# A change to a kernel

A Trainium2 kernel in raw Bass. Each change is traced through the code before it is run; then its result is given, and at the end why.

## The inputs

From the reference program:

~~~python
D_MODEL = 1024
BATCH = 1
SEQ = 512
DEPTH = 1
CHUNK = 64
N_META = 16
Q_BLOCK = 128
HEAD_DIM = 64
N_HEADS_FOX = 8
N_HEADS_SB = 8
WIDTH_FOX = N_HEADS_FOX * HEAD_DIM
WIDTH_SB = N_HEADS_SB * HEAD_DIM
D_FF = 2816
CONV_WIDTH = 3
EPS = 1e-6
SPLIT_SIZES = (WIDTH_FOX, WIDTH_FOX, WIDTH_FOX, N_HEADS_FOX,
               WIDTH_SB, WIDTH_SB, WIDTH_SB, D_MODEL, D_MODEL)
PROJ_WIDTH = sum(SPLIT_SIZES)
SPLIT_POINTS = tuple(sum(SPLIT_SIZES[:i + 1]) for i in range(len(SPLIT_SIZES) - 1))
PLE_DIM = 256
GLA_HEADS = 4
GLA_DK = 128
GLA_DV = 256
GLA_LOWRANK = 16
GLA_TAU = 16.0
GLA_CHUNK = 64
DSA_HEADS = 8
DSA_LATENT = 128
IDX_HEADS = 8
IDX_DIM = 64
TOPK_MAX = 256
REL_BUCKETS = 32
REL_MAX_DIST = 128
IN_SIZES = (
    GLA_HEADS * GLA_DK,
    GLA_HEADS * GLA_DK,
    GLA_HEADS * GLA_DV,
    GLA_HEADS * GLA_DV,
    GLA_LOWRANK,
    DSA_HEADS * DSA_LATENT,
    DSA_LATENT,
    IDX_HEADS * IDX_DIM,
    IDX_DIM,
    IDX_HEADS,
    2 * D_MODEL,
)
def setup_inputs(seed=0):
    out = dict(first_inputs(seed))
    for name, value in second_inputs(seed + 1).items():
        if name != "x":
            out[name + "_2"] = value
    return out
def setup_inputs(seed=0):
    import zlib
    import numpy as np
    out = dict(_drawn_inputs(seed))
    spreads = {}
    factors = {'conv_b': 3.174,
     'ffn1_norm_2': 4.269,
     'mix_norm_2': 2.676,
     'gla_alpha_b_2': 7.122,
     'gla_out_norm_2': 6.235,
     'ckv_norm_2': 8.0,
     'ffn2_norm_2': 5.075,
     'ple_norm_2': 8.0}
    for name, (base, spread) in spreads.items():
        noise = np.random.default_rng([zlib.crc32(name.encode()), seed]).standard_normal(out[name].shape)
        drawn = base * np.exp(spread * noise) if base else spread * noise
        out[name] = __import__('jax').numpy.asarray(drawn.astype(out[name].dtype))
    for name, factor in factors.items():
        out[name] = (out[name] * factor).astype(out[name].dtype)
    return out
~~~

## The kernel

This version passes the check below. Parts that the changes do not touch are left out, as marked.

~~~python
import math
from contextlib import ExitStack
import numpy as np
import concourse.bass as bass
from concourse import mybir
F32 = mybir.dt.float32
F32R = mybir.dt.float32r
I32 = mybir.dt.int32
ALU = mybir.AluOpType
ACT = mybir.ActivationFunctionType
AX = mybir.AxisListType
P = 128
D = 1024
KC = D // P
META = 16
SEQ = 512
T1 = SEQ + META
HALF = T1 // 2
BANK = 512
FF = 2816
FC = FF // P
# ... lines 22 to 29 left out
U_O = U_GATES + 8
U_WOUT = U_O + 4
U_UP = U_WOUT + 4
U_DOWN = U_UP + FC
U_END1 = U_DOWN + FC // 2
U_F1I = U_END1
U_F1O = U_F1I + FC
U_GQK = U_F1O + FC // 2
# ... lines 38 to 45 left out
U_DSAO = U_MG2 + 4
U_MIXO = U_DSAO + 4
U_F2I = U_MIXO + 4
# ... lines 49 to 52 left out
(G_PRE, G_MIX, G_FFN, G_POST, G_F1, G_MIX2, G_GLA, G_F2, G_PLE, G_FIN) = range(0, 80, 8)
# ... lines 54 to 58 left out
C_N = C_BF + 1
# ... lines 60 to 62 left out
    def up(self, ins):
        ins.then_inc(self.sem, 1)
        self.n += 1
        return self.n
    def wait(self, value=None):
        self.eng.wait_ge(self.sem, self.turn + (self.n if value is None else value))
    def enter(self, turns_done, per_turn):
        self.first, self.per = self.n, per_turn
# ... lines 71 to 76 left out
    cut = [tiles[:, :, s:s + P] for s in starts]
    both = [np.stack(cut[i:i + 2]) for i in range(0, len(cut), 2)]
# ... lines 79 to 135 left out
def build(nc, wstream, h0, fw, cvec, alpha_w, rel_bias, p2, ident_c, masks_c, gmask_c, onehot_c, out):
    n_units = wstream.shape[0]
    with ExitStack() as ctx:
        signals = {}
        def sig(name):
            if name not in signals:
                signals[name] = ctx.enter_context(nc.semaphore(name))
            return signals[name]
        place = {"at": 16512}
        def at(name, shape, dt=F32, offset=None):
            size = int(np.prod(shape[1:])) * 4
            if offset is None:
                offset = place["at"]
                place["at"] += (size + 31) // 32 * 32
            return nc.alloc_sbuf_tensor_at(name, list(shape), dt, offset=offset)
# ... lines 151 to 155 left out
        xhi = at("xhi", [P, KC, T1], F32R)
        xlo = at("xlo", [P, KC, T1], F32R)
        arena = place["at"]
# ... lines 159 to 162 left out
        cv = at("cv", [P, C_N])
# ... lines 164 to 167 left out
        temp = place["at"]
# ... lines 169 to 174 left out
        one_col = small[:, 0:1]
        neg_col = small[:, 1:2]
        eps_col = small[:, 2:3]
        ps = ctx.enter_context(nc.psum_tensor("ps", [P, 8 * BANK], F32))
        regions = ps[:].rearrange("p (r c) -> p r c", c=2 * BANK)
        LO = BANK - HALF
        def chunks1(b, n=2):
            return regions[:, 2 * b:2 * b + n, LO:LO + T1]
        def bank(i, n=1):
            return ps[:, i * BANK:(i + n) * BANK]
# ... lines 185 to 206 left out
        att = temp + 4 * T1 + 64
# ... lines 208 to 212 left out
        nident_r = at("nident_r", [P, P], F32R, offset=att + 16 * T1 + 5632)
        fox_p = [at(f"fox_p{i}", [P, T1], offset=gates_at + 4 * T1 * (11 + i)) for i in range(4)]
        assert 4 * T1 + 64 + 16 * T1 + 6144 <= room, room
# ... lines 216 to 221 stand in the diff
        mix = at("mix", [P, KC, SEQ], offset=x_at)
        x2hi = at("x2hi", [P, KC, SEQ], F32R, offset=x_at)
        x2lo = at("x2lo", [P, KC, SEQ], F32R, offset=x_at + 4 * KC * SEQ)
        sq = [at(f"sq{i}", [P, T1], offset=temp + 4 * T1 * i) for i in range(2)]
        nt = [at(f"nt{i}", [P, T1], offset=temp + 4 * T1 * (2 + i)) for i in range(3)]
        sq_sum = at("sq_sum", [P, T1], offset=temp + 4 * T1 * 8)
        root = [at(f"root{i}", [P, T1], offset=temp + 4 * T1 * (5 + i)) for i in range(3)]
        hhi = at("hhi", [P, FC, SEQ], F32R, offset=arena)
        hlo = at("hlo", [P, FC, SEQ], F32R, offset=arena + 4 * FC * SEQ)
# ... lines 231 to 236 stand in the diff
        outb = [at(f"outb{i}", [P, D], offset=arena + 4 * KC * SEQ + 4096 * i) for i in range(4)]
        assert room >= 19008, room
# ... lines 239 to 278 left out
        myh = at("myh", [P, 8, SEQ], F32R, offset=arena + 49152)
        myl = at("myl", [P, 8, SEQ], F32R, offset=arena + 65536)
        dt_ = [at(f"dt{i}", [P, 2, SEQ], offset=temp + 4096 * i) for i in range(2)]
# ... lines 282 to 300 left out
        SBI = [None]
# ... lines 302 to 337 left out
            return bank(4 + x)[:, 0:P * (FOX[n][1] + 1)]
        def fox_item(n, x):
# ... lines 340 to 345 stand in the diff
            return slice(64 * x, 64 * x + 64)
        def sb_width(n):
            return BANK if SBI[n] is not None else 5 * 64
        def stick_places(n, to):
# ... lines 350 to 356 left out
            every = to[:, c, 0:SEQ].rearrange("p (a b) -> p a b", b=2 * P)[:, :, 0:P]
# ... lines 358 to 368 left out
        def norm_places(n):
            T, at_ = NORMS[n]
            if T == T1:
                scale = regions[:, at_, LO:LO + T1]
                return scale, [slice(0, HALF), slice(HALF, T1)]
            return bank(at_), [slice(0, SEQ)]
# ... lines 375 to 383 stand in the diff
            sp.dma_start(cv[:], cvec).then_inc(sig("gains_in"), 16)
# ... lines 385 to 397 left out
        def _(pool):
# ... lines 399 to 413 left out
            with pool.Fori(1, n_units // 2) as i:
                for b in range(2):
# ... lines 416 to 418 left out
                    low_part(b, 3).then_inc(sig("lo_done"), 1)
# ... lines 420 to 426 stand in the diff
        def _(act):
# ... lines 428 to 434 left out
            def hi_of(u):
                if u < n_units:
                    weights_hi(u % 2, u // 2, u < 2)
            def rsqrt_of(total, share):
# ... lines 439 to 441 left out
                nc.scalar.activation(y, total, ACT.Ln, bias=eps_col, scale=share).then_inc(sig("log_done"), 1)
                act.wait_ge(sig("log_done"), n + 1)
                nc.scalar.activation(y, y, ACT.Exp, scale=-0.5).then_inc(sig("root_done"), 1)
# ... lines 445 to 478 stand in the diff
                rsqrt_of(norm_places(n)[0], 1.0 / D)
# ... lines 480 to 612 left out
            for m in range(8):
# ... lines 614 to 619 left out
                act.wait_ge(sig("y_sum"), m + 1)
# ... lines 621 to 629 stand in the diff
                act.wait_ge(sig("gate_ready"), i + (done + 1))
                if not first:
                    act.wait_ge(sig("prod"), i + done)
                return func(i)
            def conv_gate(i):
                nc.scalar.activation(gact[:], cg[:], ACT.Gelu_apprx_tanh).then_inc(sig("gate_act"), 1)
            def hidden_hi(i, unit0, done):
                b = (unit0 + 1) % 2
# ... lines 638 to 652 stand in the diff
                def silu(i):
                    nc.scalar.activation(gact[:], cg[:], ACT.Silu).then_inc(sig("gate_act"), 1)
                hi_of(unit0 + 2)
                hi_of(unit0 + 3)
                folded_root(n)
                act.wait_ge(sig("gate_ready"), done + 1)
                silu(0)
                act.wait_ge(sig("prod"), done + 1)
                nc.scalar.copy(hhi[:, 0:2, :], cvl[:]).then_inc(sig("hid_hi"), 1)
                with act.Fori(1, FC // 2) as i:
                    hidden_act(i, False, unit0, done, silu)
                    hidden_hi(i, unit0, done)
                for u in range(unit0 + FC, unit0 + FC + FC // 2 - 1):
                    hi_of(u + 2)
            swiglu(U_F1I, 1, 4)
            squares(hview, SEQ, lambda k: act.wait_ge(sig("down_evac"), KC + k + 1), U_GQK + 1)
            act.wait_ge(sig("unit_done"), U_GQK)
            act.dma_start(bucket[:], onehot_c).then_inc(sig("aux_in"), 16)
            act.dma_start(relb[:], rel_bias).then_inc(sig("aux_in"), 16)
            act.dma_start(aw[:], alpha_w).then_inc(sig("aux_in"), 16)
            act.dma_start(ga_m[:].bitcast(mybir.dt.int32), gmask_c[:, 0:P]).then_inc(sig("aux_in"), 16)
            act.dma_start(gb_m[:].bitcast(mybir.dt.int32), gmask_c[:, P:7 * P // 4]).then_inc(sig("aux_in"), 16)
            split_x(1, x2hi, SEQ)
            def in_order(u):
                act.wait_ge(sig("unit_done"), u + 1)
                if u > U_GQK:
                    act.wait_ge(sig("evac2"), u - U_GQK)
            def side_out(u0, c, dst, src, func, scale=1.0):
# ... lines 681 to 787 left out
            for n in range(ND + 3):
# ... lines 789 to 801 left out
                if 0 <= m < ND:
# ... lines 803 to 816 stand in the diff
            raw_x(G_PLE, "down_evac", lambda k: 2 * KC + k + 1)
            hi_of(U_PLEG + 1)
# ... lines 819 to 828 left out
            nc.scalar.preload_act_table_set("natural_log_exp_and_others")
# ... lines 830 to 836 stand in the diff
                                     ).then_inc(sig("fin_ready"), 1)
            act.wait_ge(sig("total_done"), 9)
# ... lines 839 to 845 left out
        def _(dve):
# ... lines 847 to 849 left out
            def add_square(n, k):
# ... lines 851 to 857 stand in the diff
                n = roots[0]
# ... lines 859 to 873 left out
                step.wait()
                return y
            def norm():
# ... lines 877 to 896 stand in the diff
                return vec.tensor_tensor(dst, pair(src), scale, ALU.mult)
            def make_x(view, gain, T, base, xh=xhi, xl=xlo):
                scale = norm()
                for k in range(KC + 1):
                    if k < KC:
                        if k >= 3:
                            dve.wait_ge(sig("x_ready"), base + k - 2)
                        vec.scalar_tensor_tensor(out=nt[k % 3][:, 0:T], in0=view(k),
                                                 scalar=cv[:, gain + k:gain + k + 1], in1=scale,
                                                 op0=ALU.mult, op1=ALU.mult).then_inc(sig("nt_ready"), 1)
                    if k >= 1:
                        dve.wait_ge(sig("xhi_ready"), base + k)
                        vec.tensor_tensor(xl[:, k - 1, 0:T], nt[(k - 1) % 3][:, 0:T],
                                          xh[:, k - 1, 0:T].bitcast(F32), ALU.subtract
                                          ).then_inc(sig("x_ready"), 1)
            def add_normed(gain, T, first_token, base, mix, low=None):
                scale = norm()
                for k in range(KC + 1):
# ... lines 915 to 920 left out
                    if k >= 1:
                        step.wait(step.n - (1 if k < KC else 0))
                        hk = h[:, k - 1, first_token:first_token + T]
                        vec.tensor_tensor(hk, hk, nt[(k - 1) % 3][:, 0:T], ALU.add
                                          ).then_inc(sig("res_ready"), 1)
                    if low is not None and k >= 2:
# ... lines 927 to 933 stand in the diff
            dve.wait_ge(sig("gains_in"), 16)
            for k in range(KC):
                dve.wait_ge(sig("xhi_ready"), k + 1)
# ... lines 937 to 1086 left out
            for n in range(SB_STEPS):
# ... lines 1088 to 1100 left out
                if n < NS:
                    for x in range(2):
                        dve.wait_ge(sig("sb_l"), sb_item(n, x))
                        if n >= 1:
                            dve.wait_ge(sig("sb_acc"), sb_item(n - 1, x))
# ... lines 1106 to 1111 stand in the diff
            for m in range(8):
                if m % 2 == 0:
# ... lines 1114 to 1123 left out
                dve.wait_ge(sig("y_evac"), m + 1)
                vec.tensor_tensor(t0[:], t0[:], t1[:], ALU.add).then_inc(sig("y_sum"), 1)
# ... lines 1126 to 1146 stand in the diff
                            ins = vec.tensor_scalar(dst[:, c, :], src, wcol, bcol, ALU.mult, ALU.add)
                        else:
                            step.wait(step.n - 1)
                            ins = vec.scalar_tensor_tensor(out=dst[:, c, :], in0=src, scalar=wcol,
                                                           in1=dst[:, c, :], op0=ALU.mult, op1=ALU.add)
                        if tap == 2 and c == 1:
                            ins.then_inc(sig(done), 1)
                        else:
# ... lines 1155 to 1168 stand in the diff
                vec.tensor_tensor(cvl[:], cvl[:], gact[:], ALU.mult).then_inc(sig("prod"), 1)
                dve.wait_ge(sig("prod"), i + 1)
# ... lines 1171 to 1178 left out
            for m in range(KC):
                if m < KC - 1:
# ... lines 1181 to 1193 stand in the diff
                    gate, value = (2, 3) if first else (unit0 % 2, 1 - unit0 % 2)
                    dve.wait_ge(sig("unit_done"), i * 2 + (unit0 + 1))
# ... lines 1196 to 1203 left out
                    vec.tensor_tensor(cvl[:], cvl[:], gact[:], ALU.mult).then_inc(sig("prod"), 1)
# ... lines 1205 to 1367 left out
                vec.tensor_tensor(gc, gc, pair(bank(2 * (u % 2), 2)), ALU.mult).then_inc(sig("evac2"), 1)
# ... lines 1369 to 1437 left out
                vec.tensor_tensor(tc_[:], tc_[:], g1[:, 2 * c:2 * c + 2, :], ALU.add).then_inc(sig("my_ready"), 1)
# ... lines 1439 to 1441 left out
            for c in range(4):
                u = U_MIXO + c
                hc = h[:, 2 * c:2 * c + 2, META:T1]
                dve.wait_ge(sig("unit_done"), u + 1)
                vec.tensor_tensor(hc, hc, pair(bank(2 * (u % 2), 2)), ALU.add).then_inc(sig("evac2"), 1)
# ... lines 1447 to 1455 stand in the diff
                by_fold(sgp[:, 2 * i:2 * i + 2, :], bank(2 * (u % 2), 2)).then_inc(sig("pg_ready"), 1)
# ... lines 1457 to 1474 left out
        def _(pe):
            mm = nc.tensor.matmul
            norms = [1]
            def tile_products(slot, tile, places, xh, xl, first, last):
                cols = slice(tile * P, (tile + 1) * P)
                for p_, (w, xx) in enumerate(((whi, xh), (whi, xl), (wlo, xh))):
                    for dst, tok in places:
                        ins = mm(dst, w[slot][:, cols], xx(tok), start=first and p_ == 0, stop=last and p_ == 2,
                                 skip_group_check=True)
                return ins
            def places_of(b, c, T):
                if T == T1:
                    r = regions[:, 2 * b + c, :]
                    return [(r[:, LO:BANK], slice(0, HALF)), (r[:, BANK:BANK + HALF], slice(HALF, T1))]
                return [(bank(2 * b + c), slice(0, SEQ))]
            def unit(b, T, xh, xl, x_base=None, chunks=2, x_sig="x_ready", to=None):
                order = [(c, k) for c in range(chunks) for k in range(KC)]
                if x_base is not None:
                    order = [(c, k) for k in range(KC) for c in range(2)]
                for c, k in order:
                    if x_base is not None and c == 0:
                        pe.wait_ge(sig(x_sig), x_base + k + 1)
                    ins = tile_products(b, 2 * k + c, places_of(b if to is None else to, c, T),
                                        lambda tok: xh[:, k, tok], lambda tok: xl[:, k, tok],
                                        k == 0, k == KC - 1)
                ins.then_inc(sig("unit_done"), 1)
            def norm():
                n = norms[0]
# ... lines 1503 to 1513 stand in the diff
                    pe.wait_ge(sig("sq_done"), 8 * n + k + 1)
                    for tok in parts:
                        ins = mm(total[:, tok], one_col.to_broadcast([P, P]), sq[k % 2][:, tok],
                                 start=(k == 0), stop=(k == KC - 1))
                    ins.then_inc(sig("sq_used" if k < KC - 1 else "total_done"), 1)
            def wide_places(banks):
                r = regions[:, banks[0] // 2, :]
                return [(r[:, LO:BANK], slice(0, HALF)), (r[:, BANK:BANK + HALF], slice(HALF, T1))]
            def chunk_tile(u, c, k, banks):
                return tile_products(u % 2, 2 * k + c, wide_places(banks), lambda tok: xhi[:, k, tok],
                                     lambda tok: xlo[:, k, tok], k == 0, k == KC - 1)
            def v_tile(u0, j, k, banks):
                w = (u0 + k // 4) % 2
                cols, tok = slice((k % 4) * BANK, (k % 4 + 1) * BANK), v_tokens(j)
# ... lines 1528 to 1680 left out
            for n in range(SB_STEPS):
                if n < NS:
# ... lines 1683 to 1698 left out
                    else:
# ... lines 1700 to 1708 left out
                        for x in range(2):
                            for q, (head, i, _) in enumerate(SBI[n]):
                                col = 0 if q == 0 else BANK - P * (i + 1)
# ... lines 1712 to 1715 left out
                if m >= 0:
                    w, subs = sb_width(m), SBI[m] if SBI[m] is not None else [(0, 4, 0)]
                    tw = P if SBI[m] is not None else 64
                    for x in range(2):
                        pe.wait_ge(sig("sb_sp"), sb_item(m, x))
                        acc_, sp_ = bank(4 + 2 * (m % 2) + x), sb_p[x]
# ... lines 1722 to 1727 stand in the diff
                                         neg_col.to_broadcast([P, P]), later.to_broadcast([P, b, tw]), start=False,
                                         stop=False, skip_group_check=True)
# ... lines 1730 to 1766 left out
            for j in range(4):
                u = U_WOUT + j
                pe.wait_ge(sig("lo_done"), u + 1)
                if j >= 2:
                    pe.wait_ge(sig("mix_ready"), j - 1)
                else:
# ... lines 1773 to 1797 stand in the diff
                        pe.wait_ge(sig("lo_done"), unit0 + q + 1)
                    if k not in seen:
# ... lines 1800 to 1822 stand in the diff
                                                lambda tok: hid_row(hhi, row, tok), lambda tok: hid_row(hlo, row, tok),
                                                first and kk == 0, last and kk == 1)
# ... lines 1825 to 1836 left out
                for q in range(rest):
# ... lines 1838 to 1841 left out
                    two((unit0 + j) % 2, j, False, j == FC // 2 - 1).then_inc(sig("unit_done"), 1)
            def hid_row(t, row, tok):
# ... lines 1844 to 1852 stand in the diff
            pe.wait_ge(sig("down_evac"), KC)
            def swiglu(unit0, layer, order):
                done, b = layer * (FC // 2), unit0 % 2
                def units_of_pair(i, after):
                    pe.wait_ge(sig("lo_done"), i * 2 + (unit0 + 1))
                    if after:
                        pe.wait_ge(sig("gate_ready"), i + done)
                    unit(b, SEQ, x2hi, x2lo)
                    pe.wait_ge(sig("lo_done"), i * 2 + (unit0 + 2))
# ... lines 1862 to 1876 stand in the diff
                def one(b, i, wait_out, base=None):
                    pe.wait_ge(sig("lo_done"), i + (u0 + 1))
# ... lines 1879 to 2078 left out
            for k in range(KC):
                pe.wait_ge(sig("fin_ready"), k + 1)
                for j in range(2):
                    ins = turn(j, k)
# ... lines 2083 to 2089 stand in the diff
            ins.then_inc(sig("total_done"), 1)
            for j in (2, 3):
# ... lines 2092 to 2100 left out
    late = r - (P - META)
# ... lines 2102 to 2113 left out
    return np.eye(P, dtype=np.float32), masks.astype(np.float32), packed, onehot
# ... lines 2115 to 2126 left out
        args.append(nc.dram_tensor(name, a.shape, _mybir.dt.from_np(a.dtype), kind="ExternalInput").ap())
    for i, (shape, dtype) in enumerate(_OUTS):
# ... lines 2129 to 2133 left out
~~~

## The check

Each version is built for the chip and then run in the instruction-level simulator with its race detector on. The run must end, and the outputs must be finite and agree with the reference within bounds. A version can fail by a data race, a semaphore race, a deadlock, NaN or inf, wrong values, a read of memory that it has not written, or a refusal by the build. The simulator fills memory that was never written with NaN and refuses most reads of bytes that still belong to an earlier tile.

## Change 1, to the kernel above

~~~diff
--- before.py
+++ after.py
@@ -216,6 +216,7 @@
         sb_l = [at(f"sb_l{i}", [P, BANK], offset=att + 2048 * i) for i in range(2)]
         sb_p = [at(f"sb_p{i}", [P, BANK], offset=att + 4096 + 2048 * i) for i in range(2)]
         sb_a = [at(f"sb_a{i}", [P, BANK], offset=att + 16 * T1 + 2048 * i) for i in range(2)]
+        sb_s = [at(f"sb_s{i}", [P, 2 * P], offset=att + 16 * T1 + 6144 + 1024 * i) for i in range(2)]
         yhi, ylo = xhi, xlo
         mix1 = at("mix1", [P, KC, T1], offset=arena)
         yt = [at(f"yt{i}", [P, T1], offset=temp + 4 * T1 * i) for i in range(4)]
@@ -231,6 +232,10 @@
         cg = at("cg", [P, 2, SEQ], offset=temp)
         gact = at("gact", [P, 2, SEQ], offset=temp + 4096)
         cvl = at("cvl", [P, 2, SEQ], offset=temp + 8192)
+        up = at("up", [P, 2, T1], offset=temp + 12288)
+        fold1 = at("fold1", [P, T1], offset=temp + 16512)
+        first_up = at("first_up", [P, 4, T1], offset=arena + 4 * FC * SEQ + 24576)
+        sqa1 = at("sqa1", [P, KC, T1], offset=arena + 4 * FC * SEQ + 4096)
         fold = at("fold", [P, SEQ], offset=temp + 12672)
         sqa = at("sqa", [P, KC, SEQ], offset=arena + 24576)
         fin = at("fin", [P, KC, SEQ], offset=arena)
@@ -340,6 +345,10 @@
             return 2 * n + x if n else 1
         def sb_item(n, x):
             return 2 * n + x + 1
+        def has_sums(n):
+            return SBI[n] is not None and SBI[n][-1][1] >= 2
+        def sums_by(n, x):
+            return 2 * sum(1 for e in range(n) if has_sums(e)) + x + 1
         def o_bank(n):
             return bank(2 + n % 2)
         def rows_of(x):
@@ -375,9 +384,12 @@
         up0, f1, g2_, f2 = U_UP % 2, U_F1I % 2, U_GQK % 2, U_F2I % 2
         NORMS = [(T1, 2), (T1, 2 * up0), (T1, 2 * (1 - up0)), (SEQ, 2 * (1 - f1)), (SEQ, 2 * (1 - f1) + 1),
                  (SEQ, 2 * (1 - g2_)), (SEQ, 2 * (1 - f2) + 1), (SEQ, 6)]
-        BY_PE = [2]
-        BY_ADDING = [1, 3, 4, 5, 6, 7, 8]
-        FOLDED = [4, 6, 7]
+        LAST_BY_PE = [1, 3]
+        FOLDED = [2, 4, 6, 7]
+        def adds_before(n):
+            return sum(6 if e in LAST_BY_PE else 7 for e in range(1, n))
+        def hview(k):
+            return h[:, k, META:T1]
         block = ctx.enter_context(nc.Block())
         @block.sync
         def _(sp):
@@ -420,7 +432,7 @@
             for k in range(1, KC):
                 pool.wait_ge(sig("sq_done"), 8 * 8 + k + 1)
                 if k >= 2:
-                    pool.wait_ge(sig("sq_added"), 7 * BY_ADDING.index(8) + k - 1)
+                    pool.wait_ge(sig("sq_added"), adds_before(8) + k - 1)
                 nc.gpsimd.tensor_tensor(sq_sum[:, 0:SEQ], sq_sum[:, 0:SEQ], sq[k % 2][:, 0:SEQ], ALU.add
                                         ).then_inc(sig("sq_added"), 1)
         @block.scalar
@@ -445,34 +457,30 @@
             def squares(view, T, wait_source, late=None):
                 n = norms[0]
                 norms[0] += 1
-                if n != 2:
-                    nc.scalar.preload_act_table_set("natural_log_exp_and_others")
+                nc.scalar.preload_act_table_set("natural_log_exp_and_others")
                 for k in range(KC):
                     wait_source(k)
-                    dst = sq[k % 2]
-                    if n in BY_PE:
-                        if k >= 2:
-                            act.wait_ge(sig("sq_used"), 7 * BY_PE.index(n) + k - 1)
-                    elif k == 0:
-                        dst = sq_sum
-                    elif k >= 3:
-                        act.wait_ge(sig("sq_added"), 7 * BY_ADDING.index(n) + k - 2)
+                    dst = sq[k % 2] if k else sq_sum
+                    if k >= 3:
+                        act.wait_ge(sig("sq_added"), adds_before(n) + k - 2)
                     nc.scalar.activation(dst[:, 0:T], view(k), ACT.Square).then_inc(sig("sq_done"), 1)
-                if late is not None:
+                if late is not None and n not in LAST_BY_PE:
                     hi_of(late)
                 act.wait_ge(sig("total_done"), n + 1)
                 total, _ = norm_places(n)
                 rsqrt_of(total, 1.0 / D)
+                if late is not None and n in LAST_BY_PE:
+                    hi_of(late)
             def split_x(turn, x, T):
                 for k in range(KC):
                     act.wait_ge(sig("nt_ready"), turn * KC + k + 1)
                     nc.scalar.copy(x[:, k, 0:T], nt[k % 3][:, 0:T]).then_inc(sig("xhi_ready"), 1)
-            def raw_x(gain, source, before):
-                for k in range(KC):
+            def raw_x(gain, source, before, chunks=range(KC), view=hview, xh=x2hi, squared=sqa):
+                for k in chunks:
                     act.wait_ge(sig(source), before(k))
-                    nc.scalar.activation(x2hi[:, k, :], hview(k), ACT.Copy, scale=cv[:, gain + k:gain + k + 1]
-                                         ).then_inc(sig("xhi_ready"), 1)
-                    nc.scalar.activation(sqa[:, k, :], hview(k), ACT.Square).then_inc(sig("sq_done"), 1)
+                    nc.scalar.activation(xh[:, k, 0:view(k).shape[-1]], view(k), ACT.Copy,
+                                         scale=cv[:, gain + k:gain + k + 1]).then_inc(sig("xhi_ready"), 1)
+                    nc.scalar.activation(squared[:, k, :], view(k), ACT.Square).then_inc(sig("sq_done"), 1)
             def folded_root(n):
                 norms[0] += 1
                 act.wait_ge(sig("total_done"), n + 1)
@@ -621,9 +629,13 @@
                 nc.scalar.copy(yhi[:, m, :], yt[2 * (m % 2)][:]).then_inc(sig("y_hi"), 1)
             for u in range(U_WOUT, U_UP - 1):
                 hi_of(u + 2)
-            squares(lambda k: mix1[:, k, :], T1, lambda k: act.wait_ge(sig("mix_ready"), k // 2 + 1), U_UP + 1)
-            squares(lambda k: h[:, k, :], T1, lambda k: act.wait_ge(sig("res_ready"), k + 1))
-            split_x(0, xhi, T1)
+            def mixed(k):
+                if k < 7:
+                    act.wait_ge(sig("mix_ready"), k // 2 + 1)
+                else:
+                    act.wait_ge(sig("unit_done"), U_WOUT + 4)
+            squares(lambda k: mix1[:, k, :] if k < 7 else regions[:, 3, LO:LO + T1], T1, mixed, U_UP + 1)
+            raw_x(G_FFN, "res_ready", lambda k: k + 1, view=lambda k: h[:, k, :], xh=xhi, squared=sqa1)
             def hidden_act(i, first, unit0, done, func):
                 b = unit0 % 2
                 weights_hi(b, i + ((unit0 - b) // 2 + 1))
@@ -638,15 +650,24 @@
                 weights_hi(b, i + ((unit0 + 1 - b) // 2 + 1))
                 act.wait_ge(sig("prod"), i + (done + 1))
                 nc.scalar.copy(hhi[:, bass.ds(i * 2, 2), :], cvl[:]).then_inc(sig("hid_hi"), 1)
-            hidden_act(0, True, U_UP, 0, conv_gate)
-            hidden_hi(0, U_UP, 0)
+            hi_of(U_UP + 2)
+            hi_of(U_UP + 3)
+            folded_root(2)
+            act.wait_ge(sig("gate_ready"), 1)
+            conv_gate(0)
+            act.wait_ge(sig("prod"), 1)
+            nc.scalar.copy(hhi[:, 0:2, :], cvl[:]).then_inc(sig("hid_hi"), 1)
             with act.Fori(1, FC // 2) as i:
                 hidden_act(i, False, U_UP, 0, conv_gate)
                 hidden_hi(i, U_UP, 0)
             for u in range(U_DOWN, U_END1 - 1):
                 hi_of(u + 2)
-            squares(lambda k: mix[:, k, :], SEQ, lambda k: act.wait_ge(sig("down_evac"), k + 1), U_END1 + 1)
-            hview = lambda k: h[:, k, META:T1]
+            def put_down(k):
+                if k < 7:
+                    act.wait_ge(sig("down_evac"), k + 1)
+                else:
+                    act.wait_ge(sig("unit_done"), U_END1)
+            squares(lambda k: mix[:, k, :] if k < 7 else bank(7), SEQ, put_down, U_END1 + 1)
             raw_x(G_F1, "res_ready", lambda k: KC + k + 1)
             def swiglu(unit0, layer, n):
                 done = layer * (FC // 2)
@@ -803,14 +824,17 @@
                     j, hd = DI[m]
                     act.wait_ge(sig("da_o"), m + 1)
                     nc.scalar.copy(x2hi[:, hd, j * P:(j + 1) * P], bank(6 + m % 2)[:, 0:P]).then_inc(sig("da_hi"), 1)
-            for u in range(U_DSAO, U_F2I - 1):
+            for u in range(U_DSAO, U_MIXO):
                 hi_of(u + 2)
-                if u < U_MIXO:
-                    i = u - U_DSAO
-                    act.wait_ge(sig("my_ready"), i + 1)
-                    nc.scalar.copy(myh[:, 2 * i:2 * i + 2, :], dt_[i % 2][:]).then_inc(sig("my_hi"), 1)
+                i = u - U_DSAO
+                act.wait_ge(sig("my_ready"), i + 1)
+                nc.scalar.copy(myh[:, 2 * i:2 * i + 2, :], dt_[i % 2][:]).then_inc(sig("my_hi"), 1)
             nc.scalar.preload_act_table_set("natural_log_exp_and_others")
-            raw_x(G_F2, "evac2", lambda k: U_MIXO - U_GQK + k // 2 + 1)
+            for u in range(U_MIXO, U_F2I):
+                c = u - U_MIXO
+                if c < 3:
+                    hi_of(u + 2)
+                raw_x(G_F2, "evac2", lambda k: U_MIXO - U_GQK + k // 2 + 1, chunks=(2 * c, 2 * c + 1))
             hi_of(U_F2I + 1)
             swiglu(U_F2I, 2, 6)
             nc.scalar.preload_act_table_set("natural_log_exp_and_others")
@@ -830,7 +854,7 @@
             for k in range(KC):
                 act.wait_ge(sig("ple_added"), k + 1)
                 if k >= 3:
-                    act.wait_ge(sig("sq_added"), 7 * BY_ADDING.index(8) + k - 2)
+                    act.wait_ge(sig("sq_added"), adds_before(8) + k - 2)
                 nc.scalar.activation(sq[k % 2][:, 0:SEQ] if k else sq_sum[:, 0:SEQ], hview(k), ACT.Square
                                      ).then_inc(sig("sq_done"), 1)
                 nc.scalar.activation(fin[:, k, :], hview(k), ACT.Copy, scale=cv[:, G_FIN + k:G_FIN + k + 1]
@@ -851,7 +875,7 @@
                 T, _ = NORMS[n]
                 dve.wait_ge(sig("sq_done"), 8 * n + k + 1)
                 if k >= 2:
-                    dve.wait_ge(sig("sq_added"), 7 * BY_ADDING.index(n) + k - 1)
+                    dve.wait_ge(sig("sq_added"), adds_before(n) + k - 1)
                 vec.tensor_tensor(sq_sum[:, 0:T], sq_sum[:, 0:T], sq[k % 2][:, 0:T], ALU.add
                                   ).then_inc(sig("sq_added"), 1)
             def refined(total, share, done=None):
@@ -877,20 +901,23 @@
                 total, _ = norm_places(norms[0])
                 norms[0] += 1
                 return refined(total, 1.0 / D)
-            def raw_low(gain, k, base):
+            def raw_low(gain, k, base, view=hview, xh=x2hi, xl=x2lo):
+                T = view(k).shape[-1]
                 dve.wait_ge(sig("xhi_ready"), base + k + 1)
-                vec.scalar_tensor_tensor(out=x2lo[:, k, :], in0=hview(k), scalar=cv[:, gain + k:gain + k + 1],
-                                         in1=x2hi[:, k, :].bitcast(F32), op0=ALU.mult, op1=ALU.subtract
+                vec.scalar_tensor_tensor(out=xl[:, k, 0:T], in0=view(k), scalar=cv[:, gain + k:gain + k + 1],
+                                         in1=xh[:, k, 0:T].bitcast(F32), op0=ALU.mult, op1=ALU.subtract
                                          ).then_inc(sig("x_ready"), 1)
-            def folded_norm(n):
-                done = 7 * BY_ADDING.index(n)
+            def folded_sums(n, squared=sqa):
+                done = adds_before(n)
                 for k in range(1, KC):
                     dve.wait_ge(sig("sq_done"), 8 * n + k + 1)
                     if k >= 2:
                         dve.wait_ge(sig("sq_added"), done + k - 1)
-                    vec.tensor_tensor(sqa[:, 0, :], sqa[:, 0, :], sqa[:, k, :], ALU.add).then_inc(sig("sq_added"), 1)
+                    vec.tensor_tensor(squared[:, 0, :], squared[:, 0, :], squared[:, k, :], ALU.add
+                                      ).then_inc(sig("sq_added"), 1)
+            def folded_norm(n, to):
                 y = norm()
-                vec.tensor_copy(fold[:], y).then_inc(sig("fold_ready"), 1)
+                vec.tensor_copy(to[:], y).then_inc(sig("fold_ready"), 1)
                 dve.wait_ge(sig("fold_ready"), FOLDED.index(n) + 1)
             def by_fold(dst, src):
                 scale = fold[:].rearrange("p (a n) -> p a n", a=1).to_broadcast([P, 2, SEQ])
@@ -927,7 +954,6 @@
                         low(k - 2)
                 if low is not None:
                     low(KC - 1)
-            hview = lambda k: h[:, k, META:T1]
             step.up(vec.memset(small[:, 0:1], 1.0))
             step.up(vec.memset(small[:, 1:2], -1.0))
             vec.memset(small[:, 2:3], EPS).then_inc(sig("cols_ready"), 1)
@@ -1106,6 +1132,18 @@
                         vec.scalar_tensor_tensor(out=sb_p[x][:, 0:w], in0=bank(4 + 2 * (n % 2) + x)[:, 0:w], scalar=0.0,
                                                  in1=sb_l[x][:, 0:w], op0=ALU.max, op1=ALU.add
                                                  ).then_inc(sig("sb_sp"), 1)
+                    for x in range(2):
+                        if not has_sums(n):
+                            continue
+                        i, sp_, sum_ = SBI[n][-1][1], sb_p[x][:, BANK - P * (SBI[n][-1][1] + 1):], sb_s[x]
+                        dve.wait_ge(sig("sb_sp"), sb_item(n, x))
+                        ins = vec.tensor_tensor(sum_[:, (i - 2) * P:(i - 1) * P], sp_[:, (i - 1) * P:i * P],
+                                                sp_[:, i * P:(i + 1) * P], ALU.add)
+                        if i == 3:
+                            step.up(ins)
+                            step.wait()
+                            ins = vec.tensor_tensor(sum_[:, 0:P], sp_[:, P:2 * P], sum_[:, P:2 * P], ALU.add)
+                        ins.then_inc(sig("sb_sum"), 1)
             for d in outs_of(FOX_STEPS + SB_STEPS - 1):
                 dense_out(d)
             stick_lo(NS - 1)
@@ -1126,21 +1164,34 @@
                 dve.wait_ge(sig("y_hi"), m + 1)
                 vec.tensor_tensor(ylo[:, m, :], t0[:], yhi[:, m, :].bitcast(F32), ALU.subtract
                                   ).then_inc(sig("y_lo"), 1)
-            for j in range(4):
+            for j in range(3):
                 u = U_WOUT + j
                 dve.wait_ge(sig("unit_done"), u + 1)
                 vec.tensor_copy(mix1[:, 2 * j:2 * j + 2, :], chunks1(u % 2)).then_inc(sig("mix_ready"), 1)
-                for k in range(1, KC):
-                    if j == (2 if k < 6 else 3):
-                        add_square(1, k)
-            dve.wait_ge(sig("mix_ready"), 4)
-            add_normed(G_MIX, T1, 0, 0, mix1)
-            dve.wait_ge(sig("res_ready"), KC)
-            make_x(lambda k: h[:, k, :], G_FFN, T1, 8)
-            def conv(dst, b, i, col, done):
+            for k in range(1, 6):
+                add_square(1, k)
+            dve.wait_ge(sig("mix_half"), 1)
+            vec.tensor_copy(mix1[:, 6, :], regions[:, 2, LO:LO + T1]).then_inc(sig("mix_ready"), 1)
+            add_square(1, 6)
+            dve.wait_ge(sig("sq_done"), 16)
+            vec.tensor_copy(mix1[:, 7, :], regions[:, 3, LO:LO + T1]).then_inc(sig("mix_ready"), 1)
+            dve.wait_ge(sig("mix_ready"), 5)
+            whole = lambda k: h[:, k, :]
+            add_normed(G_MIX, T1, 0, 0, mix1, lambda k: raw_low(G_FFN, k, KC, whole, xhi, xlo))
+            folded_sums(2, sqa1)
+            for q in range(2):
+                dve.wait_ge(sig("unit_done"), U_UP + q + 1)
+                vec.tensor_copy(first_up[:, 2 * q:2 * q + 2, :], chunks1(q)).then_inc(sig("raw_out"), 1)
+            folded_norm(2, fold1)
+            every = fold1[:].rearrange("p (a n) -> p a n", a=1)
+            dve.wait_ge(sig("raw_out"), 2)
+            vec.tensor_tensor(first_up[:], first_up[:], every.to_broadcast([P, 4, T1]), ALU.mult
+                              ).then_inc(sig("raw_scaled"), 1)
+            dve.wait_ge(sig("raw_scaled"), 1)
+            def conv(dst, up, i, col, done):
                 for tap in range(3):
                     for c in range(2):
-                        src = regions[:, 2 * b + c, LO + META - 2 + tap:LO + META - 2 + tap + SEQ]
+                        src = up[:, c, META - 2 + tap:META - 2 + tap + SEQ]
                         wcol = cv[:, bass.ds(i * 2 + (C_CW + 2 * FC * tap + col + c), 1)]
                         if tap == 0:
                             bcol = cv[:, bass.ds(i * 2 + (C_CB + col + c), 1)]
@@ -1155,14 +1206,23 @@
                             step.up(ins)
             def hidden_conv(i, first):
                 b = U_UP % 2
-                dve.wait_ge(sig("unit_done"), i * 2 + (U_UP + 1))
+                used = slice(META - 2, T1)
+                scale = every[:, :, used].to_broadcast([P, 2, SEQ + 2])
                 if not first:
+                    dve.wait_ge(sig("unit_done"), i * 2 + (U_UP + 1))
+                    vec.tensor_tensor(up[:, :, used], chunks1(b)[:, :, used], scale, ALU.mult
+                                      ).then_inc(sig("up_gate"), 1)
+                    dve.wait_ge(sig("up_gate"), i)
                     dve.wait_ge(sig("gate_act"), i)
-                conv(cg, b, i, 0, "gate_ready")
-                dve.wait_ge(sig("unit_done"), i * 2 + (U_UP + 2))
+                conv(cg, first_up[:, 0:2] if first else up, i, 0, "gate_ready")
                 if not first:
+                    dve.wait_ge(sig("gate_ready"), i + 1)
+                    dve.wait_ge(sig("unit_done"), i * 2 + (U_UP + 2))
+                    vec.tensor_tensor(up[:, :, used], chunks1(1 - b)[:, :, used], scale, ALU.mult
+                                      ).then_inc(sig("up_value"), 1)
+                    dve.wait_ge(sig("up_value"), i)
                     dve.wait_ge(sig("hid_lo"), i)
-                conv(cvl, 1 - b, i, FC, "val_ready")
+                conv(cvl, first_up[:, 2:4] if first else up, i, FC, "val_ready")
                 dve.wait_ge(sig("val_ready"), i + 1)
                 step.wait()
                 dve.wait_ge(sig("gate_act"), i + 1)
@@ -1181,13 +1241,16 @@
                     dve.wait_ge(sig("down_done"), m + 1)
                 else:
                     dve.wait_ge(sig("unit_done"), U_END1)
+                if m == KC - 1:
+                    add_square(3, 6)
+                    dve.wait_ge(sig("sq_done"), 8 * 3 + KC)
                 vec.tensor_copy(mix[:, m, :], bank(m)).then_inc(sig("down_evac"), 1)
-                if m >= 2:
+                if 2 <= m < KC - 1:
                     add_square(3, m - 1)
-            add_square(3, KC - 1)
             dve.wait_ge(sig("down_evac"), KC)
             add_normed(G_POST, SEQ, META, KC, mix, lambda k: raw_low(G_F1, k, 2 * KC))
-            folded_norm(4)
+            folded_sums(4)
+            folded_norm(4, fold)
             def swiglu(unit0, layer):
                 done = layer * (FC // 2)
                 def one(i, first):
@@ -1447,9 +1510,11 @@
                 dve.wait_ge(sig("evac2"), u - U_GQK + 1)
                 for k in (2 * c, 2 * c + 1):
                     raw_low(G_F2, k, 4 * KC)
-            folded_norm(6)
+            folded_sums(6)
+            folded_norm(6, fold)
             swiglu(U_F2I, 2)
-            folded_norm(7)
+            folded_sums(7)
+            folded_norm(7, fold)
             for i in range(4):
                 u = U_PLEG + i
                 dve.wait_ge(sig("unit_done"), u + 1)
@@ -1503,11 +1568,16 @@
                 norms[0] += 1
                 T, _ = NORMS[n]
                 total, parts = norm_places(n)
-                if n in BY_ADDING:
-                    pe.wait_ge(sig("sq_added"), 7 * (BY_ADDING.index(n) + 1))
-                    src = sqa[:, 0, :] if n in FOLDED else sq_sum
+                pe.wait_ge(sig("sq_added"), adds_before(n + 1))
+                src = sq_sum if n not in FOLDED else sqa1[:, 0, :] if n == 2 else sqa[:, 0, :]
+                for tok in parts:
+                    ins = mm(total[:, tok], one_col.to_broadcast([P, P]), src[:, tok], start=True,
+                             stop=n not in LAST_BY_PE, skip_group_check=True)
+                if n in LAST_BY_PE:
+                    pe.wait_ge(sig("sq_done"), 8 * n + KC)
                     for tok in parts:
-                        ins = mm(total[:, tok], one_col.to_broadcast([P, P]), src[:, tok], start=True, stop=True)
+                        ins = mm(total[:, tok], one_col.to_broadcast([P, P]), sq[1][:, tok], start=False, stop=True,
+                                 skip_group_check=True)
                     ins.then_inc(sig("total_done"), 1)
                     return
                 for k in range(KC):
@@ -1722,6 +1792,14 @@
                         ins = mm(acc_[:, 0:w], ntri, sp_[:, 0:w], start=False, stop=False, skip_group_check=True)
                         for q, (head, i, _) in enumerate(subs):
                             col = 0 if q == 0 else BANK - P * (i + 1)
+                            if has_sums(m) and i >= 2:
+                                pe.wait_ge(sig("sb_sum"), sums_by(m, x))
+                                mm(acc_[:, col:col + (i - 1) * P], neg_col.to_broadcast([P, P]), sb_s[x][:, 0:(i - 1) * P],
+                                   start=False, stop=False, skip_group_check=True)
+                                ins = mm(acc_[:, col + (i - 1) * P:col + i * P], neg_col.to_broadcast([P, P]),
+                                         sp_[:, col + i * P:col + (i + 1) * P], start=False, stop=False,
+                                         skip_group_check=True)
+                                continue
                             for b in range(1, i + 1):
                                 later = sp_[:, col + b * tw:col + (b + 1) * tw].rearrange("p (a c) -> p a c", a=1)
                                 ins = mm(acc_[:, col:col + b * tw].rearrange("p (b c) -> p b c", c=tw),
@@ -1773,25 +1851,24 @@
                     pe.wait_ge(sig("y_evac"), 7 + j)
                 if j == 0:
                     unit(u % 2, T1, yhi, ylo, 0, x_sig="y_lo")
+                elif j < 3:
+                    unit(u % 2, T1, yhi, ylo)
                 else:
-                    unit(u % 2, T1, yhi, ylo)
+                    for c in range(2):
+                        for k in range(KC):
+                            ins = tile_products(u % 2, 2 * k + c, places_of(u % 2, c, T1), lambda tok: yhi[:, k, tok],
+                                                lambda tok: ylo[:, k, tok], k == 0, k == KC - 1)
+                        ins.then_inc(sig("unit_done" if c else "mix_half"), 1)
             pe.wait_ge(sig("mix_ready"), 3)
             norm()
-            pe.wait_ge(sig("mix_ready"), 4)
-            norm()
-            def up_pair(i, unit0, T, done, first=False, x_base=None):
-                b = unit0 % 2
-                pe.wait_ge(sig("lo_done"), i * 2 + (unit0 + 1))
-                if not first:
-                    pe.wait_ge(sig("gate_ready"), i + done)
-                unit(b, T, xhi, xlo, x_base)
-                pe.wait_ge(sig("lo_done"), i * 2 + (unit0 + 2))
-                if not first:
-                    pe.wait_ge(sig("val_ready"), i + done)
-                else:
-                    pe.wait_ge(sig("x_ready"), x_base + KC)
-                unit(1 - b, T, xhi, xlo)
-            def raw_pair(unit0, x_base, order):
+            pe.wait_ge(sig("mix_ready"), 5)
+            def up_unit(i, q, waits):
+                b = q
+                pe.wait_ge(sig("lo_done"), i * 2 + (U_UP + q + 1))
+                if waits:
+                    pe.wait_ge(sig("up_value" if q else "up_gate"), i - 1)
+                unit(b, T1, xhi, xlo)
+            def raw_pair(unit0, x_base, order, T, xh, xl, to):
                 b, seen = unit0 % 2, set()
                 for q, k in order:
                     if ("unit", q) not in seen:
@@ -1800,23 +1877,22 @@
                         pe.wait_ge(sig("x_ready"), x_base + k + 1)
                     seen |= {("unit", q), k}
                     for c in range(2):
-                        ins = tile_products((b + q) % 2, 2 * k + c, places_of(2 + q, c, SEQ), lambda tok: x2hi[:, k, tok],
-                                            lambda tok: x2lo[:, k, tok], k == 0, k == KC - 1)
+                        ins = tile_products((b + q) % 2, 2 * k + c, places_of(to + q, c, T), lambda tok: xh[:, k, tok],
+                                            lambda tok: xl[:, k, tok], k == 0, k == KC - 1)
                     if k == KC - 1:
                         ins.then_inc(sig("unit_done"), 1)
             def down(unit0, layer):
                 pairs, up_b = (layer + 1) * (FC // 2), (unit0 - FC) % 2
                 if layer == 0:
-                    free = [(range(4 * up_b, 4 * up_b + 4), "gate_ready"),
-                            (range(4 - 4 * up_b, 8 - 4 * up_b), "val_ready")]
+                    free = [(range(0, 4), "up_gate", pairs - 1), (range(4, 8), "up_value", pairs - 1)]
                 else:
-                    free = [(range(4, 8), "hid_hi"), (range(2 * up_b, 2 * up_b + 2), "gate_ready"),
-                            (range(2 - 2 * up_b, 4 - 2 * up_b), "val_ready")]
-                all_free = [(range(KC), None)]
+                    free = [(range(4, 8), "hid_hi", pairs - 1), (range(2 * up_b, 2 * up_b + 2), "gate_ready", pairs),
+                            (range(2 - 2 * up_b, 4 - 2 * up_b), "val_ready", pairs)]
+                all_free = [(range(KC), None, 0)]
                 def two(b, j, first, last):
-                    for m, freed in [(m, f) for banks, f in (free if first else all_free) for m in banks]:
+                    for m, freed, count in [(m, f, e) for banks, f, e in (free if first else all_free) for m in banks]:
                         if freed is not None:
-                            pe.wait_ge(sig(freed), pairs - (1 if freed == "hid_hi" else 0))
+                            pe.wait_ge(sig(freed), count)
                         for kk in range(2):
                             row = j * 2 + kk
                             ins = tile_products(b, kk * KC + m, [(bank(m), slice(0, SEQ))],
@@ -1844,9 +1920,23 @@
                 if isinstance(row, int):
                     return t[:, row, tok]
                 return t[:, bass.ds(row, 1), tok].rearrange("p a n -> p (a n)")
-            up_pair(0, U_UP, T1, 0, True, 8)
-            with pe.Fori(1, FC // 2) as i:
-                up_pair(i, U_UP, T1, 0)
+            both = [(q, k) for k in range(4) for q in range(2)] + [(q, k) for q in range(2) for k in range(4, KC)]
+            raw_pair(U_UP, KC, both, T1, xhi, xlo, 0)
+            pe.wait_ge(sig("lo_done"), U_UP + 3)
+            pe.wait_ge(sig("raw_out"), 1)
+            for c in range(2):
+                if c == 1:
+                    pe.wait_ge(sig("raw_out"), 2)
+                    norm()
+                for k in range(KC):
+                    ins = tile_products(0, 2 * k + c, places_of(0, c, T1), lambda tok: xhi[:, k, tok],
+                                        lambda tok: xlo[:, k, tok], k == 0, k == KC - 1)
+            ins.then_inc(sig("unit_done"), 1)
+            pe.wait_ge(sig("fold_ready"), 1)
+            up_unit(1, 1, False)
+            with pe.Fori(2, FC // 2) as i:
+                for q in range(2):
+                    up_unit(i, q, True)
             down(U_DOWN, 0)
             pe.wait_ge(sig("down_evac"), 4)
             norm()
@@ -1862,15 +1952,15 @@
                     if after:
                         pe.wait_ge(sig("val_ready"), i + done)
                     else:
-                        pe.wait_ge(sig("fold_ready"), layer)
+                        pe.wait_ge(sig("fold_ready"), layer + 1)
                     unit(1 - b, SEQ, x2hi, x2lo)
-                raw_pair(unit0, 2 * KC * layer, order)
+                raw_pair(unit0, 2 * KC * layer, order, SEQ, x2hi, x2lo, 2)
                 norm()
                 units_of_pair(1, False)
                 with pe.Fori(2, FC // 2) as i:
                     units_of_pair(i, True)
                 down(unit0 + FC, layer)
-            swiglu(U_F1I, 1, [(q, k) for k in range(4) for q in range(2)] + [(q, k) for q in range(2) for k in range(4, KC)])
+            swiglu(U_F1I, 1, both)
             pe.wait_ge(sig("down_evac"), KC + 4)
             norm()
             def units(u0, n, xh, xl, x_base=None, x_sig="x_ready"):
@@ -2083,7 +2173,7 @@
                     if k == KC - 1:
                         ins.then_inc(sig("out_turned"), 1)
             pe.wait_ge(sig("ple_added"), KC)
-            pe.wait_ge(sig("sq_added"), 7 * len(BY_ADDING))
+            pe.wait_ge(sig("sq_added"), adds_before(9))
             for j in range(4):
                 ins = mm(bank(4)[:, j:j + 1], sq_sum[:, j * P:(j + 1) * P], one_col, start=(j == 0), stop=(j == 3),
                          skip_group_check=True)
~~~

### Trace

1. The hunks, in order.
 - 216: adds `sb_s`, two [P,256] tiles at att+16*T1+6144.
 - 231: adds `up`, `fold1`, `first_up`, `sqa1`.
 - 340: adds `has_sums`, `sums_by`.
 - 375: `LAST_BY_PE=[1,3]`, `FOLDED=[2,4,6,7]`, `adds_before`, and a shared `hview`.
 - 420, 830, 851, 2083: `sq_added` counts go through `adds_before`.
 - 445: `squares` always starts in `sq_sum`; `raw_x` gains parameters.
 - 621, 638: ACT reads chunk 7 from PSUM; norm 2 becomes folded.
 - 803: the U_MIXO `hi_of` and `raw_x` calls interleave.
 - 877: `raw_low`, `folded_sums`, `folded_norm`; 927 deletes the local `hview`.
 - 1106, 1722: `sb_sum` partial sums on DVE, read by PE.
 - 1126, 1155: mix1 copied in parts; up-projection scaled after the matmul.
 - 1181, 1447: norm 3 tail and folded calls.
 - 1503: PE `norm()`.
 - 1773, 1800, 1844, 1862: `mix_half`, `raw_pair`, `down`, first up units.

2. Space. T1=528, so att=temp+2176 and `sb_s` covers temp+16768..18816, below the 19008 that `assert room >= 19008` guarantees. `nident_r` ends at exactly temp+16768. `up` covers 12288..16512 and `fold1` 16512..18624. `sqa1` is arena+49152..66048, and `first_up` is arena+69632..78080, both inside hlo's 45056..90112. The hlo rows of pair 0 end at 49152; pair 1 is the first to touch `sqa1`, after norm 2 has been used. This closes.

3. Stick-breaking sums. For i=3: sum[1]=sp2+sp3 and sum[0]=sp1+sum[1], with `step.wait()` between them. PE applies the sums to blocks 0 and 1 and sp3 to block 2, which equals the old loop over b. The count is 2 per earlier step with sums, +x+1, which matches two increments per step. Reuse of `sb_s` in a later step follows the DVE wait on `sb_acc` of the previous item; the line that increments `sb_acc` is left out.

4. Norm 1, producers. Copies j=0..2 raise `mix_ready` to 3, chunk 6 to 4, chunk 7 to 5. ACT waits 1,1,2,2,3,3,4 and then `unit_done`. Square 7 goes to sq[1] after `sq_added` 5, when square 5 has been added. DVE adds k=1..6, so adds_before(2)=6. ACT reads region 3 (banks 6,7) before DVE does, because DVE waits `sq_done` 16. DVE's earlier read is of region 2 (banks 4,5). The Trainium skill's PSUM page says two engines collide on the same bank and quadrant; these differ. This closes.

5. PE `norm()`, n=1. It waits `sq_added` 6, multiplies `sq_sum` with start=True, stop=False, then waits `sq_done` 16 and adds `sq[1]` with start=False. Then `ins.then_inc(sig("total_done"), 1)` and `return`. The total is eight chunks, which is right. n=3 takes the same path.

6. PE `norm()`, n=2. The first `for tok in parts:` is at the outer level and multiplies `sqa1[:, 0, :]` with stop=True. Where is its `total_done` increment? The increment and `return` are context lines one level deeper, now under `if n in LAST_BY_PE:`. For n=2 that branch is skipped. Control reaches the retained `for k in range(KC):`, which waits `sq_done` 8*2+k+1 and issues `mm(total[:, tok], ..., sq[k % 2][:, tok], start=(k == 0), ...)`. So k=0 with start=True discards the sum just formed, and eight products of sq[0] and sq[1] follow. The last one increments `total_done`, once.

7. Does this hang? `sq_done` reaches 24 through raw_x's eight squares, and `total_done` still goes up by one per norm, so the loop ends. The extra `sq_used` increments meet no printed wait, because the change removed the one in `squares`. No deadlock and no semaphore race arises from this.

8. Value at n=2. sq[0] and sq[1] hold the squares of mix1 chunks 6 and 7, left from norm 1. The total becomes 4*(sum of mix6² + sum of mix7²) instead of the sum over h. It is positive and finite, but the FFN scale in `fold1` is wrong for each token. n=4 is similar, from norm 3's leftovers. n=5 counts chunks 6 and 7 four times.

9. Value at n=6. raw_x writes its squares to `sqa`, so nothing writes `sq` for this norm. sq[0] is temp+0..2048 of the used width, and sq[1] is temp+2112..4160. `dt_` is at temp+4096*i, shape [P,2,SEQ]. The last c that uses dt_[0] is c=2, where `myh[:, 2 * i:2 * i + 2, :]` is copied from `dt_[i % 2]`. The U_MIXO code printed writes h, x2hi, x2lo and sqa, not temp. So sq[0] is exactly dt_[0][:,0,:], and sq[1] is dt_[0][:,1,16:] with 16 elements of dt_[1]. These are gated mixture values, signed and not squares.

10. Consequence at n=6. The total is 4 times a column sum of some 256 signed numbers, for each of 512 tokens; negative totals for many tokens are to be expected. ACT then forms `nc.scalar.activation(y, total, ACT.Ln, bias=eps_col, scale=share)`. The bias is only 1e-6, so by the values alone the logarithm gets a negative argument and gives NaN. `folded_norm(6, fold)` copies y to `fold`, and `by_fold` multiplies the gates by it. The lines of `refined` are partly left out; nothing printed clamps the total. n=7 repeats it with `cg`, also signed.

11. Is there a race at these stray reads? At n=6 the readers come after PE waited `x_ready` from DVE instructions later than the `dt_` writes, and the `cg` writes after them follow `total_done` through the root. At n=2 DVE writes `cg` only after `folded_norm(2, fold1)`. The stray reads look ordered.

12. The remaining up-projection. With U_WOUT even (the change takes chunk 6 from region 2), slots and regions agree: U_UP writes regions 0,1 and U_UP+1 regions 2,3. The third unit's chunk 0 waits `raw_out` 1, and norm 2 in region 2 waits `raw_out` 2. PE trip i=2 waits `up_gate` 1 and `up_value` 1, raised by DVE trip 1. `down` waits for 10 of each, which is trips 1..10. These close.

13. Weighing. One structural fault is certain on every schedule: norms 2, 4, 5, 6 and 7 fall through into the old per-chunk loop. The earliest effect is a wrong finite scale at norm 2. At norm 6, by the values alone, the logarithm gets sums of signed data, so NaN is expected there. A failure by NaN is forecast, with merely wrong values as the alternative should the totals happen to stay positive.

Verdict before the run: it produces NaN or inf (chance of passing: 2 in 100).

### Result

The version deadlocked.

~~~text
DeadlockException: Deadlock detected!
simulate(): machine quiescent with 64 timeline(s) still parked — deadlock:
  core 0 I-1214: parked on SemWait { wait: SyncWait { sync_type: semaphore, id: 162, ant_name: Some("nt_ready"), wait_mode: sem_ge_imm, wait_value: Some(9), wait_reg: None }, receive_overhead_ns: 8 }
  core 0 I-13231: parked on SemWait { wait: SyncWait { sync_type: semaphore, id: 106, ant_name: Some("lo_done"), wait_mode: sem_ge_reg, wait_value: None, wait_reg: Some("SP_tmp_219") }, receive_overhead_ns: 0 }
  core 0 I-271: parked on SemWait { wait: SyncWait { sync_type: semaphore, id: 113, ant_name: Some("hi_done"), wait_mode: sem_ge_reg, wait_value: None, wait_reg: Some("Pool_tmp_268") }, receive_overhead_ns: 35 }
[cut]
~~~

## Trying a fix

I-1214 waits for `nt_ready` at 9. In `split_x` the count is `turn * KC + k + 1`, and the remaining call `split_x(1, x2hi, SEQ)` asks for 9 at k=0. The change removed `make_x(lambda k: h[:, k, :], G_FFN, T1, 8)` and `split_x(0, xhi, T1)`, so the next `make_x` is the first to raise the signal. It raises one per chunk; by k=3 it waits for ACT's copies, so 9 never comes. The `lo_done` and `hi_done` waits carry register values and likely follow; the message is cut. The copy must start at turn 0. A second fault stands by steps 6 and 8: `total_done` and `return` sit inside `if n in LAST_BY_PE:`, so folded norms and norm 5 enter the old loop. Every norm must end after its own products.

~~~diff
--- before.py
+++ after.py
@@ -694,5 +694,5 @@
             act.dma_start(ga_m[:].bitcast(mybir.dt.int32), gmask_c[:, 0:P]).then_inc(sig("aux_in"), 16)
             act.dma_start(gb_m[:].bitcast(mybir.dt.int32), gmask_c[:, P:7 * P // 4]).then_inc(sig("aux_in"), 16)
-            split_x(1, x2hi, SEQ)
+            split_x(0, x2hi, SEQ)
             def in_order(u):
                 act.wait_ge(sig("unit_done"), u + 1)
@@ -1579,12 +1579,5 @@
                         ins = mm(total[:, tok], one_col.to_broadcast([P, P]), sq[1][:, tok], start=False, stop=True,
                                  skip_group_check=True)
-                    ins.then_inc(sig("total_done"), 1)
-                    return
-                for k in range(KC):
-                    pe.wait_ge(sig("sq_done"), 8 * n + k + 1)
-                    for tok in parts:
-                        ins = mm(total[:, tok], one_col.to_broadcast([P, P]), sq[k % 2][:, tok],
-                                 start=(k == 0), stop=(k == KC - 1))
-                    ins.then_inc(sig("sq_used" if k < KC - 1 else "total_done"), 1)
+                ins.then_inc(sig("total_done"), 1)
             def wide_places(banks):
                 r = regions[:, banks[0] // 2, :]
~~~

With turn 0 the eight waits run from 1 to 8, which the single remaining `make_x` supplies. Each PE norm now raises `total_done` once, after the summed squares and, for norms 1 and 3, the last chunk. Removing the loop ends the `sq_used` increments, and no printed line waits for them. The main risk is a hidden fault further on: `fold1` starts at temp+16512, inside `root[2]`, whose role rests on left-out lines. Chance of passing: 74 in 100.

The patched version passed the check.

The run confirms that the patched program ends with right outputs; it was not run on a chip. The patch cures the fault and gives up nothing of the change. Neither hunk was tested alone, so the `norm()` hunk is not proven by itself. That one `make_x` call remains rests on left-out lines. "By k=3" is late: DVE first stops at k=1, under `if k >= 1:`, on `xhi_ready`.

## Why change 1 failed

The rule comes from the code: a turn number in `split_x` is a promise about how many `make_x` calls came before. `raw_x` and `raw_low` keep `xhi_ready` and `x_ready` in step but never raise `nt_ready`, so of these three only that count fell behind its later waits. Before the change, the removed `make_x` call supplied the first eight increments and protected the later turn. A chip would hang too: nothing else printed raises the semaphore.

The trace in hindsight. No step counted `nt_ready`. Step 1 summarised the hunk at 621 as "norm 2 becomes folded" and left out the deleted `split_x(0, xhi, T1)`; the deleted `make_x` was missed likewise. The later `split_x` call is a line that the change does not touch, and the trace never looked for `nt_ready` waits outside the hunks.

Step 7 is right that the fall-through in `norm()` does not hang by itself. The fall-through that step 6 found, with the wrong scale of step 8, is a second fault by the code, which the patched version does not have: it increments `total_done` once, with no loop after it. The stray reads of steps 9 and 10 lie at norm 6, behind the deadlock, and no run reached them with the loop in place. Step 13 failed to rank its forecast NaN behind an earlier stop, since that stop was never sought.

To carry over. When a change removes one producer and consumer pair that shares a running semaphore count, list every later wait on that semaphore whose constant includes the removed turn, and recount it from the increments that remain.
